# A change to a kernel

A Trainium2 kernel in raw Bass. Each change is traced through the code before it is run; then its result is given, and at the end why.

## The inputs

From the reference program:

~~~python
D_MODEL = 1024
BATCH = 1
SEQ = 128
DEPTH = 2
DEC_BATCH = 1
DEC_SEQ = 128
PAST_LEN = 128
GRID_W = 64
MA_HEADS = 4
MA_DK = 128
MA_DV = 128
MA_CHUNK = 64
NA_HEADS = 8
NA_DH = 64
NA_KR_MAX = 8
NA_KC = 16
NA_QB = 16
NA_KB = NA_QB + NA_KC
CTX_QBLOCK = 128
HG_HEADS = 4
HG_DK = 128
HG_DV = 128
HG_CHUNK = 32
BRANCH_W = 512
MA_W = MA_HEADS * MA_DK
NA_W = NA_HEADS * NA_DH
HG_W = HG_HEADS * HG_DK
N_GROUPS = 4
EXP_PER_GROUP = 4
N_EXPERTS = N_GROUPS * EXP_PER_GROUP
TOP_K_INNER = 2
D_EXPERT = 512
ROPE_BASE = 10000.0
LN_EPS = 1e-5
RMS_EPS = 1e-6
DEEPNORM_ALPHA = (2 * DEPTH) ** 0.25
DEEPNORM_BETA = (8 * DEPTH) ** -0.25
IN_SIZES = (MA_W, MA_W, MA_HEADS * MA_DV, MA_HEADS * MA_DV,
            MA_HEADS, MA_HEADS, MA_HEADS, MA_HEADS,
            NA_W, NA_W, NA_W,
            HG_W, HG_W, HG_W, HG_HEADS * HG_DV, HG_HEADS * HG_DV,
            D_MODEL, D_MODEL, D_MODEL)
N_IN = sum(IN_SIZES)
kernel_name = "hybrid_mlstm_natten_hgrn2_hmoe_diffusion_step"
~~~

The reference program's inputs, by name, type and shape:

~~~text
x_prompt: float32 [1, 128, 1024]
x_sample: float32 [1, 128, 1024]
c: float32 [1, 1024]
cache_na_k: float32 [1, 2, 8, 128, 64]
cache_na_v: float32 [1, 2, 8, 128, 64]
state_mlstm_C: float32 [1, 2, 2, 4, 128, 128]
state_mlstm_n: float32 [1, 2, 2, 4, 128]
state_mlstm_m: float32 [1, 2, 2, 4]
state_hgrn: float32 [1, 2, 2, 4, 128, 128]
c_ctx: float32 [1024]
w_mod: float32 [2, 1024, 6144]
b_mod: float32 [2, 6144]
w_in: float32 [2, 1024, 9232]
b_in: float32 [2, 9232]
mlstm_fbias: float32 [2, 2, 4]
hgrn_lb_logits: float32 [2, 2, 512]
na_rpb: float32 [2, 8, 15, 31]
w_branch: float32 [2, 3, 512, 1024]
w_out: float32 [2, 1024, 1024]
ln_g: float32 [2, 2, 1024]
ln_b: float32 [2, 2, 1024]
w_rg: float32 [2, 1024, 4]
w_re: float32 [2, 1024, 16]
w_e1: float32 [2, 16, 1024, 512]
w_e3: float32 [2, 16, 1024, 512]
w_e2: float32 [2, 16, 512, 1024]
~~~

## The kernel

This version passes the check below. Parts that the changes do not touch are left out, as marked.

~~~python
from contextlib import ExitStack
import numpy as np
import concourse.bass as bass
from concourse import mybir
F32 = mybir.dt.float32
U8 = mybir.dt.uint8
I32 = mybir.dt.int32
ALU = mybir.AluOpType
ACT = mybir.ActivationFunctionType
X = mybir.AxisListType.X
P = 128
D = 1024
DEPTH = 2
G = 2
KT = D // P
W = 512
HEADS = 4
DK = 128
NAH, NAD = 8, 64
# ... lines 20 to 23 left out
NEG = -1.0e30
TINY, LN_MAX = 1.0e-19, 1.0e19
# ... lines 26 to 34 left out
CAP = P // 2
# ... lines 36 to 39 left out
CF_F, CF_B, CQ, CI, AQ, AK, AV, AO, BQ, BK, BV, CG = range(12)
CHUNK_COL = [3600, 4112, 4624, 5136, 0, 512, 1024, 1536, 2064, 2576, 3088, 5648] + [6160 + W * j for j in range(6)]
GATES_COL = 2048
GATE_BUF = [CF_F, CF_B, CQ, CI, AQ, AK]
LEVELS = [64, 32, 16, 8, 4, 2, 1]
NL = len(LEVELS)
# ... lines 46 to 49 left out
SHIFT, SCALE, GATE = (0, 3), (1, 4), (2, 5)
def mod_row(vec, half_, g):
    return 2 * (2 * vec + half_) + g
# ... lines 53 to 57 left out
assert len(MOD_SLOT) == N_MOD
def fields(sizes):
    at, out = 0, {}
    for name, n in sizes:
        out[name] = (at, n)
# ... lines 63 to 78 stand in the diff
    T_ROUNDS += [("max", _g, 0), ("decay", _g, 0), ("turn", _g, 0), ("scores", _g, 0), ("read_f", _g, 0), ("read_b", _g, 0)]
    T_ROUNDS += [("state", 0, 0), ("norm_state", 0, 0)] if _g == 0 else [("inter_b", 1, 0)]
    T_ROUNDS += [("gate", _g, 0)]
for _g in range(G):
    T_ROUNDS += [("na_turn", _g, 0)] + [("na_cache", _g, 0)] * (_g == 1)
    for _p in range(2):
        T_ROUNDS += [("na_scores", _g, _p), ("na_probs", _g, _p), ("na_out", _g, _p)]
NH, NT = len(H_ROUNDS), len(T_ROUNDS)
# ... lines 87 to 93 stand in the diff
        q = max([q] + [ready_quarter(c, g) for c, g in needs(r)])
        at.append(q)
        q += 1 + SPARE.get(r[0], 0)
    return at
def h_needs(r):
    kind, g, _ = r
    return {"prep": [(CQ, g)], "out": [(CI, g)], "gate": [(CG, g)]}.get(kind, [])
def t_needs(r):
    kind, g, _ = r
    return {"turn": [(AK, g)], "read_f": [(AV, g)], "gate": [(AO, g)], "na_turn": [(BK, g)], "na_out": [(BV, g)]}.get(kind, [])
TURN_AT = QUARTERS - 4
LB_AT = 8
H_AT = plan(H_ROUNDS, 0, h_needs)
# ... lines 107 to 109 left out
def build(nc, dram, out):
    ctx = ExitStack()
    with ctx:
        def sb(name, shape, dt=F32):
            return ctx.enter_context(nc.sbuf_tensor(name, shape, dt))
        def sem(name):
            return ctx.enter_context(nc.semaphore(name))
# ... lines 117 to 123 stand in the diff
        ch = sb("ch", [P, G, 12, W])
        lb = sb("lb", [P, 2, W])
        scT = sb("scT", [P, KT, G])
        scZ = sb("scZ", [P, KT, ZC + MROWS])
        rows = sb("rows", [P, W])
        row_mem = nc.dram_tensor("row_mem", (DEPTH, MROWS * W), F32, kind="Internal").ap()
        mod = sb("mod", [P, 4, MROWS])
        hbuf = sb("hbuf", [P, 13 * W])
# ... lines 132 to 143 stand in the diff
        y = hbuf[:, 0:4 * W].rearrange("p (g n) -> p g n", g=G)
        lnb = hbuf[:, 4 * W:8 * W].rearrange("p (a n) -> p a n", a=2)
        gate_b = hbuf[:, 8 * W:12 * W].rearrange("p (a n) -> p a n", a=2 * G)
        lnt = hbuf[:, 12 * W:13 * W]
        row_sum = hbuf[0:MROWS, 12 * W:13 * W]
# ... lines 149 to 157 left out
        chf = ch[:, :, :, :].rearrange("p g c n -> p (g c n)")
# ... lines 159 to 161 left out
        lb_m = chf[:, 18 * W:20 * W].rearrange("p (d n) -> p d n", d=2)
# ... lines 163 to 213 left out
        psum = ctx.enter_context(nc.psum_tensor("psum", [P, 8, W], F32))
        PJ, EX, PP, T = 0, 2, 4, 6
        BRANCH = [AO, BQ, CG]
        TURNED = [T, PP, T]
        BR_BANK = [2, 0]
        SPREAD = [(6, 7), (3, 2)]
        def bank(b, n=1):
# ... lines 221 to 228 stand in the diff
            return ap.unsqueeze(2).to_broadcast([P, 4, n])
        def c_(name):
            a, n = CONST[name]
            return const[:, a:a + n]
        def l_(name):
            a, n = LDATA[name]
            return ldata[:, a:a + n]
        ident = c_("ident")
        ones = c_("ones").to_broadcast([P, P])
        level_mask = c_("level_mask").bitcast(U8).rearrange("p (i n) -> p i n", i=NL)
# ... lines 239 to 245 stand in the diff
        fold = c_("fold")
        rpb = l_("rpb").rearrange("p (a n) -> p a n", a=2)
        w_gates = l_("w_gates").rearrange("p (k n) -> p k n", k=KT)
        w_route = l_("w_route").rearrange("p (k n) -> p k n", k=KT)
        m0 = l_("m0").rearrange("p (d g h) -> p d g h", d=2, g=G)
# ... lines 251 to 256 left out
        slot_used = sem("slot_used")
        ln_loaded = sem("ln_loaded")
        silu_c = sem("silu_c")
        exp_c = sem("exp_c")
        lb_max = sem("lb_max")
# ... lines 262 to 267 stand in the diff
        xt_filled = sem("xt_filled")
        xt_read, xt_read_act = sem("xt_read"), sem("xt_read_act")
        mod_ready = sem("mod_ready")
        rows_summed = sem("rows_summed")
        rows_copied = sem("rows_copied")
        rows_stored = sem("rows_stored")
        proj_filled = sem("proj_filled")
        proj_read = sem("proj_read")
        sig_exp = sem("sig_exp")
        gates_ready = sem("gates_ready")
# ... lines 278 to 284 stand in the diff
        h_square = sem("h_square")
        t_half = sem("t_half")
        t_back = sem("t_back")
        br_turned = sem("br_turned")
        br_ready = sem("br_ready")
# ... lines 290 to 322 left out
        dve_tick, pool_tick, act_tick, pe_tick, sp_tick = (sem(f"{n}_tick") for n in ("dve", "pool", "act", "pe", "sp"))
# ... lines 324 to 326 left out
        hgrn_stored = sem("hgrn_stored")
        y_stored = sem("y_stored")
        N_STATE = 4 * 16
        class Chain:
            def __init__(self, eng, s, per, index=0):
                self.eng, self.s, self.per, self.index, self.n = eng, s, per, index, 0
            def __call__(self, ins, alone=None):
                self.n += 1
                ins.then_inc(self.s, 1)
                self.eng.wait_ge(self.s, self.index * self.per + self.n)
                if alone is not None:
                    self.eng.sem_inc(alone, 1)
            def close(self):
                assert self.n <= self.per, (self.s, self.n)
                if self.n < self.per:
                    self.eng.sem_inc(self.s, self.per - self.n)
# ... lines 343 to 351 left out
        def step(l, p, e):
            return l * STEPS + p * NE + (e + 1)
        def credit(eng, counts):
            for s, per in counts:
                eng.sem_inc(s, per)
# ... lines 357 to 359 left out
        def skip(eng, l, counts):
            for s, per in counts:
                eng.wait_ge(s, (l * PASSES + 1) * (NE * per) + per)
                eng.sem_inc(s, (PASSES - 1) * NE * per)
        def fullest_expert(eng, l):
            eng.wait_ge(fullest_ready, l + 1)
            eng.sem_inc(ticks[eng], 1)
# ... lines 367 to 375 left out
        N_HALF = {"forget": 2, "decay": 1, "gate": 1, "na_scores": 1}
        half_before = [sum(N_HALF.get(r[0], 0) for r in T_ROUNDS[:n]) for n in range(NT)]
        halves = sum(N_HALF.get(r[0], 0) for r in T_ROUNDS)
        def half(l, n, i=0):
            return l * halves + (half_before[n] + i + 1)
        def in_order(h_round, t_round, q):
            for n in range(NH):
                if H_AT[n] == q:
                    h_round(n)
            for n in range(NT):
                if T_AT[n] == q:
                    t_round(n)
        T_CHUNK = {(kind, g): c for g in range(G) for kind, c in (("turn", AK), ("read_f", AV), ("na_turn", BK), ("na_out", BV))}
# ... lines 389 to 395 stand in the diff
                sp.dma_start(ring[:, j, :], dram["stream"][l * SLOTS + i]).then_inc(slot_loaded[j], 16)
            def norm_and_gates(l, sub):
                r = mod_row(GATE[sub], 0, 0)
                sp.dma_start(lnb, dram["ln"][l * 2 + sub]).then_inc(ln_loaded, 16)
                sp.wait_ge(rows_stored, l * 16 + 16)
                sp.dma_start(gate_b.rearrange("p a n -> p (a n)"),
                             row_mem[l, r * W:(r + 2 * G) * W].unsqueeze(0).to_broadcast([P, 2 * G * W])).then_inc(ln_loaded, 16)
            with sp.Fori(0, DEPTH) as l:
                def small_data():
                    sp.dma_start(ldata[:, :BIG_LDATA], dram["ldata"][l, :, :BIG_LDATA]).then_inc(ldata_loaded, 16)
                    sp.dma_start(lb_e, dram["lb_logits"]).then_inc(ldata_loaded, 16)
                with sp.If(l > 0):
                    sp.wait_ge(ldata_free, l + 1)
                    sp.dma_start(l_("b_rows"), dram["ldata"][l, :, BIG_LDATA:]).then_inc(b_rows_loaded, 16)
                    small_data()
                for i in range(N_MOD + N_IN):
                    load(l, i, i % RING)
                    if i == RING - 1:
                        with sp.If(l < 1):
                            sp.dma_start(l_("b_rows"), dram["ldata"][l, :, BIG_LDATA:]).then_inc(b_rows_loaded, 16)
# ... lines 416 to 418 left out
                    if i in IN_SLOT:
                        c = IN_SLOT.index(i)
                        sp.wait_ge(proj_read, l * (2 * N_IN) + (2 * c + 2))
                        sp.dma_start(bias_ring[:, c % RING, :], dram["b_in"][l * N_IN + c]).then_inc(bias_loaded[c % RING], 16)
                for i in range(N_MOD + N_IN, FIRST_EXPERT_SLOT):
                    load(l, i, i % RING)
                    if i == N_MOD + N_IN:
                        sp.wait_ge(h_dve, l * NH + NH)
                        sp.wait_ge(h_act, l * NH + NH)
                        sp.wait_ge(h_pool, l * NH + NH)
# ... lines 429 to 438 left out
                def no_pass():
                    for j in range(3):
                        sp.wait_ge(slot_loaded[j], arrived_e(l, 1, -1))
                        sp.sem_inc(slot_loaded[j], (PASSES - 1) * 16 * NE)
# ... lines 443 to 450 left out
            sp.wait_ge(hgrn_stored, 16 * DEPTH)
        @block.tensor
        def _(pe):
            pe.sem_inc(slot_used, RING)
# ... lines 455 to 460 left out
            def turn(b, src):
                for j in range(4):
                    mm = pe.transpose(psum[:, b, j * P:(j + 1) * P], src[:, j * P:(j + 1) * P], ident)
                return mm
            def turn_x(l, sub, g, at):
                pe.wait_ge(x_ready, l * 4 + (2 * sub + g + 1))
                for b in range(2):
                    turn(at + b, x[:, g, b * W:(b + 1) * W]).then_inc(xt_filled, 1)
# ... lines 469 to 492 left out
            with pe.Fori(0, DEPTH) as l:
                def h_round(n):
                    kind, g, i = H_ROUNDS[n]
                    if n:
                        pe.wait_ge(h_act, l * NH + n)
                        pe.wait_ge(h_dve, l * NH + n)
                        pe.wait_ge(h_pool, l * NH + n)
                    if kind in ("prep", "silu", "gate"):
                        pe.sem_inc(h_pe, 1)
                    if kind == "turn":
                        turn(EX, ch[:, g, CQ, :])
                        turn(EX + 1, ch[:, g, CF_F, :])
                        turn(PP, ch[:, g, CF_B, :]).then_inc(h_pe, 1)
# ... lines 506 to 535 stand in the diff
                    if n:
                        pe.wait_ge(t_act, l * NT + n)
                        pe.wait_ge(t_dve, l * NT + n)
                        pe.wait_ge(t_pool, l * NT + n)
                    if (kind, g) in T_CHUNK:
                        pe.wait_ge(proj_read, proj(l, T_CHUNK[kind, g], g))
                    mm = None
                    tiles = [slice(h * P, (h + 1) * P) for h in range(HEADS)]
# ... lines 544 to 547 left out
                    if kind == "cumsum":
                        for d in range(2):
                            mm = pe.matmul(psum[:, T, d * 8:d * 8 + 8], tri[d], lf[:, d, :, :].rearrange("p g h -> p (g h)"),
                                           start=True, stop=True)
                    if kind in ("max", "decay"):
# ... lines 553 to 775 left out
                def no_pass():
                    pe.wait_ge(slot_used, used_e(l, 1, 0, -1))
                    pe.sem_inc(slot_used, (PASSES - 1) * 3 * NE)
                    skip(pe, l, PE_STEP)
                further_passes(pe, expert_pass(0), expert_pass, no_pass)
                pe.wait_ge(spread_added, step(l, PASSES, 0) * 4)
        @block.scalar
        def _(act):
# ... lines 784 to 786 left out
            act.activation(mod_scratch, scT[:, :, :], ACT.Exp, scale=-1.0).then_inc(exp_c, 1)
            def modulate(l, sub, g, at):
                act.wait_ge(mod_ready, l * 2 + (sub + 1))
                act.wait_ge(xt_filled, l * 8 + (4 * sub + 2 * g + 2))
                for j in range(4):
                    scale, shift = (mod[:, j, r:r + 1] for r in (mod_row(SCALE[sub], 1, g), mod_row(SHIFT[sub], 1, g)))
                    ins = act.activation(hT[:, 4 + j, g * P:(g + 1) * P], psum[:, at + 1, j * P:(j + 1) * P], ACT.Identity,
                                         scale=scale, bias=shift)
                ins.then_inc(xt_read_act, 1)
            with act.Fori(0, DEPTH) as l:
# ... lines 797 to 799 left out
                def h_round(n):
                    kind, g, i = H_ROUNDS[n]
                    act.wait_ge(h_pe, l * NH + (n + 1))
                    if kind == "prep":
                        act.wait_ge(proj_read, proj(l, CQ, g))
                        act.activation(hsig, ch[:, g, CF_F:CQ + 1, :].rearrange("p c n -> p (c n)"), ACT.Exp, scale=-1.0)\
                           .then_inc(h_exp, 1)
                        act.wait_ge(h_plus, l * (2 * G) + (g + 1))
                        link(act.activation(hsig, hsig, ACT.Ln))
# ... lines 809 to 828 stand in the diff
                    elif kind == "gate":
                        act.wait_ge(proj_read, proj(l, CG, g))
                        s = hbuf[:, 0:W]
                        act.activation(s, ch[:, g, CG, :], ACT.Exp, scale=-1.0).then_inc(h_exp, 1)
                        act.wait_ge(h_plus, l * (2 * G) + (G + g + 1))
                        link(act.activation(s, s, ACT.Ln))
                        act.activation(s, s, ACT.Exp, scale=-1.0).then_inc(h_act, 1)
                def t_round(n):
                    kind, g, i = T_ROUNDS[n]
                    act.wait_ge(t_pe, l * NT + (n + 1))
                    if kind == "gates":
                        act.activation(parts, psum[:, T, 0:G * P], ACT.Copy).then_inc(t_act, 1)
                    elif kind == "forget":
                        act.wait_ge(t_half, half(l, n, 0))
                        act.activation(fn, fn, ACT.Exp).then_inc(t_back, 1)
                        act.wait_ge(t_half, half(l, n, 1))
                        act.activation(fn, fn, ACT.Ln).then_inc(t_act, 1)
                    elif kind == "decay":
                        act.wait_ge(t_half, half(l, n))
                        act.wait_ge(t_pool, l * NT + n)
                        for d in range(2):
                            for h in range(HEADS):
                                hp = slice(h * P, (h + 1) * P)
# ... lines 852 to 855 left out
                        act.activation(ex[:, :, g, :], mt[:, :, g, :], ACT.Exp, scale=-1.0).then_inc(t_act, 1)
                    elif kind == "turn":
                        act.activation(kTa, bank(T + 1), ACT.Copy, scale=QSCALE).then_inc(t_act, 1)
                    elif kind == "state":
                        link(act.activation(em, bank(T, 2), ACT.Copy))
                        act.dma_start(out["C"][l].rearrange("d h k e -> k d h e"),
                                      em.rearrange("p d (h n) -> p d h n", h=HEADS)).then_inc(state_stored, 16)
                        act.sem_inc(t_act, 1)
                    elif kind == "norm_state":
# ... lines 865 to 869 left out
                        act.sem_inc(t_act, 1)
                    elif kind == "gate":
# ... lines 872 to 874 left out
                        act.activation(am, ch[:, g, AO, :], ACT.Exp, scale=-1.0).then_inc(t_back, 1)
                        act.wait_ge(t_half, half(l, n))
                        link(act.activation(am, am, ACT.Ln))
                        act.activation(am, am, ACT.Exp, scale=-1.0).then_inc(t_act, 1)
                    elif kind == "na_turn":
                        act.activation(na_qT, bank(T), ACT.Copy, scale=NSCALE).then_inc(t_act, 1)
                    elif kind == "na_scores":
                        act.wait_ge(t_half, half(l, n))
                        act.activation(tbuf[:, 0:(1 + g) * W], tbuf[:, 0:(1 + g) * W], ACT.Exp).then_inc(t_act, 1)
                    elif kind == "na_probs" and g == 1:
                        act.activation(na_pT[:, 1, :], bank(T + 1), ACT.Copy).then_inc(t_act, 1)
                    else:
                        act.sem_inc(t_act, 1)
# ... lines 888 to 955 left out
                def expert(p, e, last=False):
# ... lines 957 to 963 left out
                    act.activation(ehidT, psum[:, 5, 0:FE // 2], ACT.Copy).then_inc(hidT_ready, 1)
                    act.wait_ge(slot_used, used_e(l, p, e, 2))
                    act.activation(e_out, bank(5), ACT.Copy).then_inc(eout_ready, 1)
# ... lines 967 to 983 left out
        def _(dve):
            tt, ts, stt = dve.tensor_tensor, dve.tensor_scalar, dve.scalar_tensor_tensor
            dve.sem_inc(ldata_free, 1)
            dve.sem_inc(x_ready, G)
            dve.sem_inc(proj_read, 2 * RING)
# ... lines 989 to 991 left out
            dve.memset(scZ[:, :, :], 0.0).then_inc(dve_tick, 1)
            dve.wait_ge(exp_c, 1)
            ts(mod_scratch, mod_scratch, 1.0, None, ALU.add).then_inc(dve_tick, 1)
            dve.wait_ge(dve_tick, 2)
            dve.reciprocal(mod_scratch, mod_scratch).then_inc(dve_tick, 1)
            dve.wait_ge(dve_tick, 3)
            tt(scZ[:, :, ZC:ZC + G], scT[:, :, :], mod_scratch, ALU.mult).then_inc(silu_c, 1)
            with dve.Fori(0, DEPTH) as l:
# ... lines 1000 to 1002 left out
                tt(rows[:, :], bank(T), l_("b_rows"), ALU.add).then_inc(rows_added, 1)
# ... lines 1004 to 1009 left out
                def modulate(sub, g, at):
                    dve.wait_ge(xt_filled, l * 8 + (4 * sub + 2 * g + 1))
                    for j in range(4):
                        scale, shift = (mod[:, j, r:r + 1] for r in (mod_row(SCALE[sub], 0, g), mod_row(SHIFT[sub], 0, g)))
                        ins = ts(hT[:, j, g * P:(g + 1) * P], psum[:, at, j * P:(j + 1) * P], scale, shift, ALU.mult, ALU.add)
                    ins.then_inc(xt_read, 1)
                for g in range(G):
                    modulate(0, g, 2 * g)
                def h_round(n):
                    kind, g, i = H_ROUNDS[n]
                    dve.wait_ge(h_pe, l * NH + (n + 1))
                    if kind == "prep":
                        dve.wait_ge(h_exp, l * (3 * G) + (2 * g + 1))
# ... lines 1023 to 1049 stand in the diff
                        link(dve.tensor_reduce(h4, heads(att), X, ALU.add))
                        ts(h4, h4, 1.0 / DK, RMS_EPS, ALU.mult, ALU.add).then_inc(h_square, 1)
                        dve.wait_ge(h_act, l * NH + (n + 1))
                        tt(heads(o_norm[:, g, :]), heads(o_sb), over_cols(h4b), ALU.mult).then_inc(h_dve, 1)
                    elif kind == "gate":
                        s = hbuf[:, 0:W]
                        dve.wait_ge(h_exp, l * (3 * G) + (2 * G + g + 1))
                        ts(s, s, 1.0, LN_MAX, ALU.add, ALU.min).then_inc(h_plus, 1)
                        dve.wait_ge(h_act, l * NH + (n + 1))
                        link(tt(s, s, ch[:, g, CG, :], ALU.mult))
                        tt(ch[:, g, CG, :], s, o_norm[:, g, :], ALU.mult).then_inc(h_dve, 1)
                def t_round(n):
                    kind, g, i = T_ROUNDS[n]
                    dve.wait_ge(t_pe, l * NT + (n + 1))
                    if kind == "forget":
                        z = psum[:, T, 0:32].rearrange("p (g d t h) -> p d g t h", g=G, d=2, t=2)
                        b = l_("b_gates").rearrange("p (d t h) -> p d t h", d=2, t=2)
# ... lines 1067 to 1077 left out
                        tt(lf, fz, fn, ALU.subtract).then_inc(t_dve, 1)
                    elif kind == "cumsum":
                        flat = [v.rearrange("p d g h -> p (d g h)") for v in (bc, ig)]
                        link(dve.tensor_copy(flat[0], psum[:, T, 0:16]))
                        tt(flat[1], flat[1], flat[0], ALU.subtract).then_inc(t_dve, 1)
# ... lines 1083 to 1087 left out
                    elif kind == "decay":
                        for d in range(2):
                            ins = tt(heads(em[:, d, :]), over_heads(mask[1 - d]), heads(bank(T + d)), ALU.subtract)
                            if g == 0:
                                last = (P - 1) * (1 - d)
                                ins = tt(ws[:, d, :], ig[:, d, g, :], heads(bank(T + d))[:, :, last], ALU.subtract)
                        ins.then_inc(t_half, 1)
                        dve.wait_ge(t_act, l * NT + (n + 1))
                        dve.sem_inc(t_dve, 1)
                    elif kind == "turn":
                        dve.tensor_copy(qTa, bank(T)).then_inc(t_dve, 1)
                    elif kind == "scores":
                        for d in range(2):
                            ins = tt(em[:, d, :], em[:, d, :], bank(T), ALU.mult)
                        ins.then_inc(t_dve, 1)
# ... lines 1103 to 1117 left out
                    elif kind in ("read_b", "inter_b"):
                        terms = [(T, rr[:, 1, :])] + [(T + 1, wi[:, 0, 1, :])] * g if kind == "read_b" else [(T, wi[:, 1, 1, :])]
                        for j, (b, s) in enumerate(terms):
                            link(tt(heads(am), heads(bank(b)), over_cols(s), ALU.mult))
                            ins = tt(hs, hs, am, ALU.add)
# ... lines 1123 to 1198 left out
                def finish(sub, g):
                    dve.wait_ge(ln_loaded, l * 64 + (32 * sub + 32))
                    for hf in range(2):
                        if sub == 0:
# ... lines 1203 to 1206 left out
                            src = bank(2 * hf + g)
                        else:
                            src = y_moe[:, g, hf * W:(hf + 1) * W]
# ... lines 1210 to 1265 left out
                def pick(n, e):
                    for g in range(G):
                        ins = ts(e_pick[:, g, :], c_("iota"), rank[:, g, bass.ds(e, 1)], None, ALU.is_equal)
                    ins.then_inc(pick_ready, 1)
                def select(n, e):
                    for g in range(G):
                        ins = ts(e_sel[:, g, :].rearrange("p (a n) -> p a n", a=2), c_("iota").unsqueeze(1).to_broadcast([P, 2, CAP]),
# ... lines 1273 to 1278 left out
                def silu(n):
# ... lines 1280 to 1302 left out
                def expert_pass(p):
# ... lines 1304 to 1310 left out
                    dve.sem_inc(dve_tick, 1)
# ... lines 1312 to 1320 left out
                def no_pass():
                    dve.sem_inc(rank_moved, PASSES - 1)
                    skip(dve, l, DVE_STEP)
                further_passes(dve, expert_pass(0), next_pass, no_pass)
                dve.wait_ge(spread_added, step(l, PASSES, 0) * 4)
# ... lines 1326 to 1330 left out
        def _(pool):
            tt = pool.tensor_tensor
            pool.wait_ge(start_loaded, 48)
            with pool.Fori(0, DEPTH) as l:
                link = Chain(pool, pool_chain, 64, l)
                pool.wait_ge(ldata_loaded, l * 32 + 32)
# ... lines 1337 to 1364 stand in the diff
                        pool.sem_inc(h_pool, 1)
                def diagonal(v, g):
                    for d in range(2):
                        ins = tt(heads(dg[:, d, :]), over_heads(ident), over_cols(v[:, d, g, :]), ALU.mult)
                    return ins
                def t_round(n):
# ... lines 1371 to 1376 left out
                    elif kind == "max":
                        pool.wait_ge(t_dve, l * NT + (n + 1))
                        tt(mt[:, :, g, :], bc[:, :, g, :], mx[:, :, g, :], ALU.add)
                        tt(wi[:, :, g, :], m0[:, :, g, :], mx[:, :, g, :], ALU.subtract)
                        diagonal(mx, g).then_inc(t_pool, 1)
                    elif kind == "decay" and g == 1:
# ... lines 1383 to 1385 left out
                        for c in (AQ, AK):
                            v = ch[:, 1, c, :]
                            tt(heads(am), heads(v), over_heads(c_("cos")), ALU.mult)
                            for b in range(2):
                                ins = tt(halves_(hs)[:, :, :, b, :], halves_(v)[:, :, :, 1 - b, :],
                                         sin[:, :, b, :].unsqueeze(1).to_broadcast([P, 4, 2, 32]), ALU.mult)
                            link(ins)
                            ins = tt(v, am, hs, ALU.add)
                            if c == AQ:
                                link(ins)
                        ins.then_inc(t_pool, 1)
                    elif kind == "read_b" and g == 0:
                        pool.sem_inc(pool_tick, 1)
                        link(pool.tensor_scalar(ws, ws, QSCALE, None, ALU.mult))
                        for d in range(2):
                            ins = tt(heads(dg[:, d, :]), heads(ch[:, 0, AK, :]), over_cols(ws[:, d, :]), ALU.mult)
                        ins.then_inc(t_pool, 1)
                    else:
                        pool.sem_inc(t_pool, 1)
                def lower_bounds():
                    assert DEPTH == 2
                    pool.wait_ge(lb_top, l + 1)
                    for j in range(DEPTH):
                        ins = tt(lb_e[:, :, j, :], lb_e[:, :, j, :], lb_m, ALU.subtract)
                    ins.then_inc(lb_max, 1)
                    pool.wait_ge(lb_exp, l * 2 + 1)
# ... lines 1412 to 1418 stand in the diff
                    in_order(h_round, t_round, q)
                    c, g = q // 4, (q // 2) % 2
                    if q % 2 and c >= 12:
                        pool.wait_ge(sig_exp, l * 12 + ((c - 12) * 2 + g + 1))
                        pool.sem_inc(pool_tick, 1)
                        pool.tensor_scalar(sig, sig, 1.0, LN_MAX, ALU.add, ALU.min).then_inc(sig_plus, 1)
                link.close()
def constants():
    i = np.arange(P)
    c = np.zeros((P, N_CONST), np.float32)
    def put(name, v):
        a, n = CONST[name]
        c[:, a:a + n] = np.asarray(v, np.float32).reshape(P, n)
    row, col = i[:, None], i[None, :]
    put("ident", row == col)
# ... lines 1434 to 1473 left out
def kernel(**inputs):
# ... lines 1475 to 1488 left out
    for l in range(DEPTH):
        for c in range(N_MOD):
            stream[l, MOD_SLOT[c]] = tiles(v["w_mod"][l][:, c * W:(c + 1) * W], KT)
        for c in range(N_IN):
            cols = slice(CHUNK_COL[c], CHUNK_COL[c] + W)
# ... lines 1494 to 1503 left out
        def put(name, a):
            at, n = LDATA[name]
# ... lines 1506 to 1508 left out
        bias = v["na_rpb"][l].reshape(NAH, -1)[:, np.maximum(where, 0)]
        bias = np.where(where[None] >= 0, bias, np.float32(NEG))
# ... lines 1511 to 1525 left out
        past = np.zeros((P, DEPTH), np.float32)
# ... lines 1527 to 1531 left out
    const = constants()
    arrays = {
# ... lines 1534 to 1542 left out
    arrays = {f"in_{k}": np.ascontiguousarray(a) for k, a in arrays.items()}
# ... lines 1544 to 1546 left out
    dram = {k[3:]: nc.dram_tensor(k, a.shape, mybir.dt.from_np(a.dtype), kind="ExternalInput").ap() for k, a in arrays.items()}
# ... lines 1548 to 1553 left out
~~~

## The check

Each version is built for the chip and then run in the instruction-level simulator with its race detector on. The run must end, and the outputs must be finite and agree with the reference within bounds. A version can fail by a data race, a semaphore race, a deadlock, NaN or inf, wrong values, a read of memory that it has not written, or a refusal by the build. The simulator fills memory that was never written with NaN and refuses most reads of bytes that still belong to an earlier tile.

## Change 1, to the kernel above

~~~diff
--- before.py
+++ after.py
@@ -63,16 +63,18 @@
         at += n
     return out, at
 CONST, N_CONST = fields([("ident", P), ("tri_f", P), ("tri_b", P), ("rest_f", P), ("rest_b", P),
-                         ("below", P), ("above", P), ("level_f", NL * P), ("level_b", NL * P),
+                         ("below", P), ("above", P),
                          ("cos", P), ("sin", P), ("iota", CAP), ("fold", MROWS), ("ones", 1), ("first", 4),
-                         ("level_mask", NL * P // 4)])
+                         ("level_mask", NL * P // 4), ("level_f", NL * P), ("level_b", NL * P)])
+CONST_USED = CONST["level_f"][0]
 LDATA, N_LDATA = fields([("C0", 2 * W), ("S0", 2 * W), ("rpb", 2 * W), ("ck", W), ("cv", W), ("w_gates", KT * MROWS),
                          ("w_route", KT * MROWS), ("b_gates", 16), ("fbias", 8), ("n0", 8), ("m0", 16),
                          ("past", DEPTH), ("b_rows", W)])
 BIG_LDATA = LDATA["b_rows"][0]
 H_ROUNDS = []
 for _g in range(G):
-    H_ROUNDS += [("prep", _g, 0), ("silu", _g, 0), ("turn", _g, 0)] + [("level", _g, i) for i in range(NL + 1)] + [("out", _g, 0)]
+    H_ROUNDS += [("prep", _g, 0), ("silu", _g, 0), ("turn", _g, 0)] + [("level", _g, i) for i in range(NL + 1)]
+    H_ROUNDS += [("keys", _g, 0)] * (_g == 0) + [("out", _g, 0)]
 H_ROUNDS += [("gate", 0, 0), ("gate", 1, 0)]
 T_ROUNDS = [("gates", 0, 0), ("forget", 0, 0), ("cumsum", 0, 0)]
 for _g in range(G):
@@ -87,7 +89,7 @@
 QUARTERS = 4 * N_IN
 def ready_quarter(chunk, g):
     return 4 * chunk + 2 * g + 2
-SPARE = {"prep": 2, "silu": 3, "state": 1, "norm_state": 2}
+SPARE = {"prep": 2, "silu": 1, "state": 1, "norm_state": 2}
 def plan(rounds, first, needs):
     at, q = [], first
     for r in rounds:
@@ -117,7 +119,7 @@
         ring = sb("ring", [P, RING, SLOT])
         bias_ring = sb("bias_ring", [P, RING, W])
         fullest = sb("fullest", [P, 1], I32)
-        const = sb("const", [P, N_CONST])
+        const = sb("const", [P, CONST_USED])
         ldata = sb("ldata", [P, N_LDATA])
         x = sb("x", [P, G, D])
         hT = sb("hT", [P, KT, G * P])
@@ -132,12 +134,16 @@
         o_norm = sb("o_norm", [P, G, W])
         tbuf = sb("tbuf", [P, 8 * W])
         sm = sb("sm", [P, 640])
-        log_f = hbuf[:, 0:2 * W].rearrange("p (d n) -> p d n", d=2)
-        k_T = hbuf[:, 2 * W:4 * W].rearrange("p (d n) -> p d n", d=2)
-        decay = hbuf[:, 4 * W:6 * W].rearrange("p (d n) -> p d n", d=2)
-        q_dec = hbuf[:, 6 * W:8 * W].rearrange("p (d n) -> p d n", d=2)
-        k_dec = hbuf[:, 8 * W:10 * W].rearrange("p (d n) -> p d n", d=2)
-        q_T = hbuf[:, 10 * W:11 * W]
+        qk = hbuf[:, 0:4 * W].rearrange("p (a n) -> p a n", a=4)
+        K_F, Q_B, Q_F, K_B = range(4)
+        h_tmp = hbuf[:, 0:2 * W].rearrange("p (d n) -> p d n", d=2)
+        h_sig = hbuf[:, 4 * W:6 * W].rearrange("p (d n) -> p d n", d=2)
+        q_T = hbuf[:, 4 * W:5 * W]
+        k_sum = hbuf[:, 5 * W:6 * W]
+        k_x = hbuf[:, 6 * W:7 * W]
+        f_T = hbuf[:, 7 * W:9 * W].rearrange("p (d n) -> p d n", d=2)
+        k_tok = f_T
+        h_state = hbuf[:, 9 * W:11 * W].rearrange("p (d n) -> p d n", d=2)
         att = hbuf[:, 11 * W:12 * W]
         o_sb = hbuf[:, 12 * W:13 * W]
         hsig = hbuf[:, 4 * W:7 * W]
@@ -221,8 +227,18 @@
             return psum[:, b, :] if n == 1 else psum[:, b:b + n, :]
         def heads(ap):
             return ap.rearrange("p (h n) -> p h n", h=HEADS)
-        def half_blocks(ap, i, side):
-            return ap.rearrange("p (m s n) -> p m s n", s=2, n=LEVELS[i])[:, :, side, :]
+        def crossing(first, second, half, cols):
+            base, step = qk[:, first, cols], (second - first) * W + half
+            return bass.AP(base.tensor, base.offset, [base.ap[0], [2 * half, base.ap[1][1] // (2 * half)], [step, 2], [1, half]])
+        def totals(half):
+            if half == 1:
+                return f_T
+            at = 9 * W + 2 * (W - 2 * W // half)
+            return hbuf[:, at:at + 2 * W // half].rearrange("p (d n) -> p d n", d=2)
+        def widen(engine, arrays, half, side):
+            v = qk[:, arrays, :].rearrange("p d (m s n) -> p d m s n", s=2, n=half)[:, :, :, side, :]
+            other = totals(half).rearrange("p d (m s) -> p d m s", s=2)[:, :, :, 1 - side]
+            return engine.tensor_tensor(v, v, other.unsqueeze(3).to_broadcast([P, 2, W // (2 * half), half]), ALU.mult)
         def over_heads(ap):
             return ap.unsqueeze(1).to_broadcast([P, HEADS, P])
         def over_cols(ap, n=P):
@@ -239,7 +255,6 @@
         tri = [c_("tri_f"), c_("tri_b")]
         rest = [c_("rest_f"), c_("rest_b")]
         mask = [c_("below"), c_("above")]
-        level = [c_("level_f").rearrange("p (i n) -> p i n", i=NL), c_("level_b").rearrange("p (i n) -> p i n", i=NL)]
         C0 = l_("C0").rearrange("p (d h n) -> p d h n", d=2, h=HEADS)
         S0 = l_("S0").rearrange("p (d h n) -> p d h n", d=2, h=HEADS)
         sig = l_("b_rows")
@@ -262,6 +277,7 @@
         lb_exp = sem("lb_exp")
         lb_top = sem("lb_top")
         lb_sum = sem("lb_sum")
+        lb_ready = sem("lb_ready")
         rows_added = sem("rows_added")
         cols_filled = sem("cols_filled")
         x_ready = sem("x_ready")
@@ -278,7 +294,7 @@
         sig_plus = sem("sig_plus")
         h_pe, h_act, h_dve, h_pool = sem("h_pe"), sem("h_act"), sem("h_dve"), sem("h_pool")
         t_pe, t_act, t_dve, t_pool = sem("t_pe"), sem("t_act"), sem("t_dve"), sem("t_pool")
-        h_scores = sem("h_scores")
+        h_widened = sem("h_widened")
         h_exp = sem("h_exp")
         h_plus = sem("h_plus")
         h_forget = sem("h_forget")
@@ -389,7 +405,7 @@
         block = ctx.enter_context(nc.Block())
         @block.sync
         def _(sp):
-            for dst, src in ((const[:, :], dram["const"]), (x[:, :, :], dram["x"]), (scT[:, :, :], dram["c_cols"])):
+            for dst, src in ((const[:, :], dram["const"][:, :CONST_USED]), (x[:, :, :], dram["x"]), (scT[:, :, :], dram["c_cols"])):
                 sp.dma_start(dst, src).then_inc(start_loaded, 16)
             def load(l, i, j):
                 sp.wait_ge(slot_used, l * USES + (i + 1))
@@ -506,30 +522,25 @@
                     if kind == "level":
                         for h in range(HEADS):
                             hp = slice(h * P, (h + 1) * P)
-                            mm = pe.matmul(psum[:, PP, hp], k_dec[:, 0, hp], q_dec[:, 0, hp] if i else q_T[:, hp],
-                                           start=True, stop=True)
-                        mm.then_inc(h_scores, 1)
-                        for d in range(2):
-                            if i == NL and g == 0:
-                                mm = pe.matmul(bank(EX + d), rest[d], log_f[:, d, :], start=True, stop=True)
-                                continue
-                            for h in range(HEADS):
-                                mm = pe.matmul(psum[:, EX + d, h * P:(h + 1) * P], log_f[:, d, h * P:(h + 1) * P],
-                                               level[d][:, i, :] if i < NL else tri[d], start=True, stop=True)
+                            mm = pe.matmul(psum[:, PP, hp], (k_x if i else k_sum)[:, hp],
+                                           crossing(Q_B, Q_F, 1 << (i - 1), hp) if i else q_T[:, hp], start=True, stop=True)
                         mm.then_inc(h_pe, 1)
+                    if kind == "keys":
+                        turn(EX, qk[:, K_F, :])
+                        turn(EX + 1, qk[:, K_B, :]).then_inc(h_pe, 1)
                     if kind == "out":
                         pe.wait_ge(proj_read, proj(l, CI, g))
                         if g == 0:
                             for d in range(2):
                                 for h in range(HEADS):
                                     hp = slice(h * P, (h + 1) * P)
-                                    pe.matmul(psum[:, EX + d, hp], k_dec[:, d, hp], ch[:, g, CI, hp], start=True, stop=True)
+                                    pe.matmul(psum[:, EX + d, hp], k_tok[:, d, hp], ch[:, g, CI, hp], start=True, stop=True)
                         for h in range(HEADS):
                             hp = slice(h * P, (h + 1) * P)
                             mm = pe.matmul(psum[:, PP, hp], att[:, hp], ch[:, g, CI, hp], start=True, stop=(g == 0))
                             if g == 1:
                                 for d in range(2):
-                                    mm = pe.matmul(psum[:, PP, hp], q_dec[:, d, hp], S0[:, d, h, :], start=False, stop=(d == 1))
+                                    mm = pe.matmul(psum[:, PP, hp], qk[:, (Q_F, Q_B)[d], hp], S0[:, d, h, :], start=False, stop=(d == 1))
                         mm.then_inc(h_pe, 1)
                 def t_round(n):
                     kind, g, i = T_ROUNDS[n]
@@ -809,20 +820,25 @@
                         act.activation(hsig, hsig, ACT.Exp, scale=-1.0).then_inc(h_exp, 1)
                         act.sem_inc(h_act, 1)
                     elif kind == "silu":
-                        act.wait_ge(h_forget, l * G + (g + 1))
-                        act.activation(log_f, k_dec, ACT.Ln).then_inc(h_act, 1)
+                        act.sem_inc(h_act, 1)
                     elif kind == "turn":
-                        if g == 1:
-                            act.wait_ge(hgrn_stored, l * 16 + 16)
-                        act.activation(k_T[:, 0, :], bank(EX + 1), ACT.Copy)
-                        act.activation(k_T[:, 1, :], bank(PP), ACT.Copy).then_inc(h_act, 1)
+                        act.activation(f_T, bank(EX + 1, 2), ACT.Copy).then_inc(h_forget, 1)
+                        act.activation(qk[:, K_F::3, :], bank(EX + 1, 2), ACT.Copy, scale=-1.0, bias=1.0).then_inc(h_act, 1)
                     elif kind == "level":
-                        act.activation(decay, bank(EX, 2), ACT.Exp).then_inc(h_act, 1)
+                        if i < NL:
+                            if i:
+                                act.wait_ge(h_widened, l * (2 * G * NL) + 2 * (g * NL + i))
+                            act.activation(k_x.rearrange("p (m s n) -> p m s n", s=2, n=1 << i), crossing(K_F, K_B, 1 << i, slice(0, W)),
+                                           ACT.Copy).then_inc(h_act, 1)
+                        else:
+                            act.sem_inc(h_act, 1)
+                    elif kind == "keys":
+                        act.activation(k_tok, bank(EX, 2), ACT.Copy).then_inc(h_act, 1)
                     elif kind == "out":
                         if g == 0:
-                            link(act.activation(k_T, bank(EX, 2), ACT.Copy))
+                            link(act.activation(h_state, bank(EX, 2), ACT.Copy))
                             act.dma_start(out["hgrn"][l].rearrange("d h k e -> k d h e"),
-                                          k_T.rearrange("p d (h n) -> p d h n", h=HEADS)).then_inc(hgrn_stored, 16)
+                                          h_state.rearrange("p d (h n) -> p d h n", h=HEADS)).then_inc(hgrn_stored, 16)
                         act.wait_ge(h_square, l * G + (g + 1))
                         link(act.activation(h4b, h4, ACT.Ln))
                         act.activation(h4b, h4b, ACT.Exp, scale=-0.5).then_inc(h_act, 1)
@@ -1023,27 +1039,25 @@
                         ts(hsig, hsig, 1.0, LN_MAX, ALU.add, ALU.min).then_inc(h_plus, 1)
                         dve.sem_inc(h_dve, 1)
                     elif kind == "silu":
+                        if g == 0:
+                            dve.wait_ge(lb_ready, l + 1)
                         dve.wait_ge(h_exp, l * (3 * G) + (2 * g + 2))
+                        link(stt(out=h_tmp, in0=h_sig, scalar=1.0, in1=lb[:, :, :], op0=ALU.subtract, op1=ALU.mult))
+                        stt(out=ch[:, g, CF_F:CF_B + 1, :], in0=h_sig, scalar=TINY, in1=h_tmp, op0=ALU.max, op1=ALU.subtract)
                         tt(ch[:, g, CQ, :], ch[:, g, CQ, :], hsig[:, 2 * W:3 * W], ALU.mult).then_inc(h_dve, 1)
                     elif kind == "turn":
-                        dve.tensor_copy(q_T, bank(EX)).then_inc(h_dve, 1)
+                        dve.tensor_copy(q_T, bank(EX))
+                        dve.wait_ge(h_forget, l * G + (g + 1))
+                        tt(qk[:, Q_B, :], bank(EX), f_T[:, 1, :], ALU.mult)
+                        tt(qk[:, Q_F, :], bank(EX), f_T[:, 0, :], ALU.mult).then_inc(h_dve, 1)
                     elif kind == "level":
-                        dve.wait_ge(h_scores, l * (G * (NL + 1)) + (g * (NL + 1) + i + 1))
                         if i == 0:
-                            link(tt(heads(att), heads(bank(PP)), over_heads(ident), ALU.mult))
+                            tt(heads(att), heads(bank(PP)), over_heads(ident), ALU.mult).then_inc(h_dve, 1)
                         else:
-                            dve.sem_inc(dve_tick, 1)
-                            link(dve.copy_predicated(heads(att), over_heads(level_mask[:, i - 1, :]), heads(bank(PP))))
-                        dve.wait_ge(h_act, l * NH + (n + 1))
-                        if i < NL:
-                            for side in range(2):
-                                ins = tt(half_blocks(q_dec[:, 0, :], i, side), half_blocks(q_T, i, side),
-                                         half_blocks(decay[:, 1 - side, :], i, side), ALU.mult)
-                            ins.then_inc(h_dve, 1)
-                        elif g == 1:
-                            tt(q_dec, decay, q_T.unsqueeze(1).to_broadcast([P, 2, W]), ALU.mult).then_inc(h_dve, 1)
-                        else:
-                            dve.sem_inc(h_dve, 1)
+                            widen(dve, slice(Q_F, K_B + 1), 1 << (i - 1), 1).then_inc(h_widened, 1)
+                            dve.copy_predicated(heads(att), over_heads(level_mask[:, NL - i, :]), heads(bank(PP))).then_inc(h_dve, 1)
+                    elif kind == "keys":
+                        dve.sem_inc(h_dve, 1)
                     elif kind == "out":
                         link(dve.tensor_copy(o_sb, bank(PP)))
                         link(tt(att, o_sb, o_sb, ALU.mult))
@@ -1337,28 +1351,18 @@
                 def h_round(n):
                     kind, g, i = H_ROUNDS[n]
                     pool.wait_ge(h_pe, l * NH + (n + 1))
-                    if kind == "prep":
-                        pool.wait_ge(h_exp, l * (3 * G) + (2 * g + 2))
-                        s, t = decay, k_dec
-                        link(tt(t, s, lb[:, :, :], ALU.mult))
-                        link(tt(s, s, t, ALU.subtract))
-                        link(tt(s, s, lb[:, :, :], ALU.add), pool_tick)
-                        pool.tensor_scalar(ch[:, g, CF_F:CF_B + 1, :], s, -1.0, 1.0, ALU.mult, ALU.add)
-                        pool.tensor_scalar(t, s, TINY, None, ALU.max).then_inc(h_forget, 1)
-                        pool.wait_ge(h_forget, l * G + (g + 1))
-                        pool.sem_inc(h_pool, 1)
-                    elif kind == "turn":
+                    if kind == "turn":
                         pool.wait_ge(h_act, l * NH + (n + 1))
-                        tt(k_dec[:, 0, :], k_T[:, 0, :], k_T[:, 1, :], ALU.add).then_inc(h_pool, 1)
-                    elif kind == "level":
-                        pool.wait_ge(h_act, l * NH + (n + 1))
+                        tt(k_sum, qk[:, K_F, :], qk[:, K_B, :], ALU.add).then_inc(h_pool, 1)
+                    elif kind == "level" and i:
+                        half_ = 1 << (i - 1)
+                        if (g, i) == (1, 1):
+                            pool.wait_ge(hgrn_stored, l * 16 + 16)
+                        widen(pool, slice(K_F, Q_B + 1), half_, 0).then_inc(h_widened, 1)
                         if i < NL:
-                            for side in range(2):
-                                ins = tt(half_blocks(k_dec[:, 0, :], i, side), half_blocks(k_T[:, side, :], i, side),
-                                         half_blocks(decay[:, side, :], i, side), ALU.mult)
+                            pairs = totals(half_).rearrange("p d (m s) -> p d m s", s=2)
+                            ins = tt(totals(2 * half_), pairs[:, :, :, 0], pairs[:, :, :, 1], ALU.mult)
                             ins.then_inc(h_pool, 1)
-                        elif g == 0:
-                            tt(k_dec, ch[:, 0, CF_F:CF_B + 1, :], decay, ALU.mult).then_inc(h_pool, 1)
                         else:
                             pool.sem_inc(h_pool, 1)
                     else:
@@ -1412,7 +1416,7 @@
                     tt(lb_m, lb_e[:, :, 0, :], lb_e[:, :, 1, :], ALU.add).then_inc(lb_sum, 1)
                     pool.wait_ge(lb_exp, l * 2 + 2)
                     link(tt(lb_m, lb_m, lb_e[:, :, 1, :], ALU.mult), pool_tick)
-                    link(pool.tensor_scalar(lb[:, :, :], lb_m, l_("past")[:, 1:2], None, ALU.mult))
+                    link(pool.tensor_scalar(lb[:, :, :], lb_m, l_("past")[:, 1:2], None, ALU.mult), lb_ready)
                 for q in range(QUARTERS):
                     if q == LB_AT:
                         lower_bounds()
~~~

### Trace

1. The diff in order.
- `CONST`: `level_f`, `level_b` move to the end; `const` shrinks to `CONST_USED`, and the load is sliced to match.
- `H_ROUNDS` gains `keys` for g=0; `SPARE["silu"]` becomes 1.
- `hbuf` is re-divided: `qk` 0:4W, `q_T` 4W, `k_sum` 5W, `k_x` 6W, `f_T`/`k_tok` 7W:9W, `h_state` 9W:11W.
- New helpers `crossing`, `totals`, `widen`.
- New semaphores `lb_ready`, `h_widened`; `h_scores` goes; `h_forget` is reused.
- PE: new level matmuls, `keys` transposes, `out` operands.
- ACT: `silu`, `turn`, `level`, `keys`, `out`.
- DVE: `silu`, `turn`, `level`, `keys`.
- Pool: `prep` work is removed; `turn` and `level` are new; `lb_ready` is raised in `lower_bounds`.

2. Constants. `CONST_USED` is the offset of `level_f`, so everything before it, `level_mask` included, is loaded by the sliced DMA. The list `level` goes, and its printed uses go with it. This closes.

3. `totals` bounds. half=2 starts at 9W with W columns; half=4 starts at 10W with W/2; half=64 starts at 11W-W/16 with W/32. All stay inside 9W:11W. The largest one written is `totals(64)`, at i=6. This overlaps `h_state`, whose DMA leaves during `out` g=0; Pool's `if (g, i) == (1, 1)` waits for `hgrn_stored` before writing `totals(2)`. Pool's later write of `totals(2)` is closed by that wait.

4. `crossing` with K_F, K_B has step 3W+half; with Q_B, Q_F it has W+half. At half=1 a head gives 64 blocks of 2 by 1; at half=64 it gives one block of 2 by 64. That is partition plus three free dims, with partitions from dim 0 alone as the Trainium skill's SBUF page requires. `k_x` is viewed with the same m, s, n split for ACT.

5. Arithmetic. `silu` gives `max(sig,TINY) - (sig-1)*lb`, the forget gate. `turn` puts CF_F in bank 3 and CF_B in bank 4, so `bank(EX + 1, 2)` is right and `K_F::3` picks slots 0 and 3. At i=1 the mask index is NL-1=6, half 1; at i=7 it is 0, half 64. K_F's first half is multiplied by the second half's total and Q_F's second half by the first half's, which are the right decays. The values agree.

6. `lb`: DVE now reads `lb`, written by Pool. `link(..., lb_ready)` waits on the chain count before raising `lb_ready`, and DVE waits for `l + 1`. `prep` needs CQ at quarter 10, after `LB_AT` = 8. Closed.

7. `turn`: DVE reads `f_T` after `h_forget` reaches `l*G+g+1`, raised by the ACT instruction that writes `f_T`. DVE reads bank 2 while ACT reads banks 3 and 4, so no bank is shared. Pool's `k_sum` waits for `h_act` of that round. Closed.

8. Level counts. `h_widened` rises twice per round for i=1..7, so 14 per g. ACT at g=0, i=1 waits for 2; at i=6 for 12; at g=1, i=1 for 16. No later round can start before ACT finishes, as PE waits for `h_act`, so a count cannot be met by the wrong pair. At i=NL, ACT does only `act.sem_inc(h_act, 1)` and waits for no widening.

9. Does every level round order Pool's widening before the next round's PE reads? For i=1..6 Pool's last instruction, the `totals` product, carries `.then_inc(h_pool, 1)`, and ACT additionally waits for `h_widened` before raising `h_act`. Ordered. For i=7 the lines are `widen(pool, slice(K_F, Q_B + 1), half_, 0).then_inc(h_widened, 1)` and then the bare `pool.sem_inc(h_pool, 1)`. No wait stands between them.

10. Is that bare increment a completion signal? The Trainium skill's PSUM page states that semaphore ops run on the sequencer, which waits only for dispatch of earlier engine instructions, so a trailing increment can fire while the work is in flight. The removed Pool `prep` code had exactly the missing line: `pool.wait_ge(h_forget, ...)` before `pool.sem_inc(h_pool, 1)`. So `h_pool` can reach its value while Pool still writes K_F and Q_B.

11. Could another edge order it? At g=0 the next round is `keys`: PE waits for `h_act`, `h_dve`, `h_pool` at n. `h_act` comes from a bare `sem_inc` gated only by `h_pe`. `h_dve` comes from DVE's own `copy_predicated`, which covers DVE's widening of Q_F and K_B but not Pool's. Nothing waits for `h_widened` = 14; the next wait is 16, in g=1. PE then runs `turn(EX, qk[:, K_F, :])` while Pool multiplies K_F's first halves in place. The read is unordered against the write.

12. The same happens at g=1: after i=7 comes `out`, whose matmul reads `qk[:, (Q_F, Q_B)[d], hp]`, and Q_B is Pool's array. In g=0 PE only reads Q_B before the widening, so K_F is met first.

13. DVE `prep` also has a bare `sem_inc(h_dve, 1)`, but there ACT waits on `h_plus` and DVE on `h_exp`, so data is ordered. The i=7 round has no such wait.

14. `keys` otherwise: PE, ACT, DVE and Pool each raise their counter once, Pool by the `else`; `k_tok` overwrites `f_T` after its last reader at i=1. No deadlock shows in the counts. Copy_predicated follows `widen` with no wait directly in front.

15. Weighing: the arithmetic, counts and shapes hold, while the last level round leaves Pool's write of K_F unordered with PE's transposes, on every layer. The race detector should report that access first; a builder refusal of the 4-D moving operand is a smaller possibility.

Verdict before the run: it fails with a data race (chance of passing: 7 in 100).

### Result

The version failed with a data race.

~~~text
RaceCondition: Single-core race (core 0)
READ(hbuf) without proper synchronization with prior op WRITE(hbuf) which is Pool instruction #30, but this READ is only synchronized with Pool instructions through #29.
Prior Instruction I-5625 :  PL TensorTensor wait:S[h_pe]>=R[Pool_tmp_5622] out=[dt.float32@hbuf_set:[[6656, 128], [128, 8], [1, 64]]] in=[dt.float32@hbuf_set:[[6656, 128], [128, 8], [1, 64]], dt.float32@hbuf_set+5601:[[6656, 128], [2, 8], [0, 64]]] op=AluOpType.mult  update:S[h_widened]++1
Current Instruction I-1273 :  PE Matmult wait:S[h_pool]>=R[PE_tmp_1268] out=[dt.float32@psum_set+1024:[[4096, 128], [1, 128]]] in=[dt.float32@const_set:[[1477, 128], [1, 128]], dt.float32@hbuf_set:[[6656, 128], [1, 128]]] start_tensor_calc=True stop_tensor_calc=True is_transpose=True tile_size=(128, 128) tile_position=(0, 0) 
~~~

## Trying a fix

Steps 9 to 11 found it: Pool #30 (I-5625, 8 blocks of 64, total at 5601) is the half-64 `widen`; I-1273 is the `keys` transpose into bank 2. Pool must wait for its completion before the bare `h_pool` increment, which also covers g=1's `out`.

~~~diff
--- before.py
+++ after.py
@@ -1365,4 +1365,5 @@
                             ins.then_inc(h_pool, 1)
                         else:
+                            pool.wait_ge(h_widened, l * (2 * G * NL) + 2 * (g * NL + i))
                             pool.sem_inc(h_pool, 1)
                     else:
~~~

At i=7 Pool now waits for 14 or 28 per layer, which needs both its own and the Vector engine's widening. The latter depends only on `h_pe`, already raised, so no deadlock arises, and later increments follow `h_pool`. The matmuls on Q_B in `out` are ordered too. The remaining risk is a fault hidden behind this first race, such as reuse of `hbuf` across layers or the values; the printed lines show neither. Chance of passing: 85 in 100.

The patched version passed the check.

The run confirms that the race is gone in the simulator and that no second fault stood behind it; the patched version was not run on a chip. The patch cures the fault. At i=7 Pool's queue now waits for its own widening and for the Vector engine's, which PE already awaits through `h_dve`. It gives up Pool's overlap of later independent work with those two. The printed lines show no other place to mend.

## Why change 1 failed

The rule is that of step 10, from the Trainium skill's PSUM page: a sequencer-only increment follows dispatch, not completion. In the kernel before the change, the bare increment of the last g=1 level round followed no Pool computation; in g=0 the `tt` carried `h_pool` itself. A chip could read half-updated K_F (not run).

The trace in hindsight. Steps 9 to 11 decided it, and they hold. Recounted: `h_widened` gets 14 increments per g, and in layer 0 the next wait after 12 is 16. Step 12's further case, Q_B read by `out` in g=1, has the same cause; the failing run did not reach it, and the added wait covers it at 28. The patched version settles the doubt in step 15 about the 4-D moving operand for the build and simulator: `crossing` is unchanged and was accepted. No deciding step rested on left-out lines.

To carry over. Where a round's counter is raised by a bare `sem_inc` after a compute instruction that increments another semaphore, check that a wait which counts that instruction's increment, or another wait ordered after its completion, stands before the next round's reader, the last loop trip included.
